# A change to a kernel

A Trainium2 kernel in Tile for eight cores. Each change is traced through the code before it is run; then its result is given, and at the end why.

## The inputs

From the reference program:

~~~python
D_MODEL = 1024
BATCH = 1
SEQ = 128
DEPTH = 2
DEC_BATCH = 1
DEC_SEQ = 128
PAST_LEN = 128
GRID_W = 64
N_EVEN = (DEPTH + 1) // 2
N_ODD = DEPTH // 2
POOL_WINDOWS = (2, 4, 8, 16)
POOL_GROUPS = 4
POOL_GROUP_DIM = D_MODEL // 8
POOL_DIM = POOL_GROUPS * POOL_GROUP_DIM
HEAD_DIM = 64
N_Q_HEADS = (D_MODEL // 2) // HEAD_DIM
N_KV_HEADS = 2
Q_PER_KV = N_Q_HEADS // N_KV_HEADS
Q_DIM = N_Q_HEADS * HEAD_DIM
KV_DIM = N_KV_HEADS * HEAD_DIM
ATTN_WINDOW = 128
ATTN_BLOCK = 128
ATTN_SCALE = HEAD_DIM ** -0.5
ROPE_BASE = 10000.0
ROPE_AXIS_DIM = HEAD_DIM // 2
IN_AB = POOL_DIM + Q_DIM + 2 * KV_DIM
MIX_AB = POOL_DIM + Q_DIM
CONV_DIM = D_MODEL
CONV_WIDTH = 31
N_GROUPS = 4
EXPERTS_PER_GROUP = 4
N_EXPERTS = N_GROUPS * EXPERTS_PER_GROUP
TOP_K_IN_GROUP = 2
EXPERT_HIDDEN = D_MODEL // 2
EPS = 1e-6
NEG_BIG = -1e30
kernel_name = "hybrid_pool_swa_conformer_hmoe_dit_step"
~~~

## The kernel

This version passes the check below. Parts that the changes do not touch are left out, as marked.

~~~python
import numpy as np
import ml_dtypes
from concourse import mybir
import concourse.bass as bass
BF = mybir.dt.bfloat16
F32 = mybir.dt.float32
I32 = mybir.dt.int32
A = mybir.AluOpType
AF = mybir.ActivationFunctionType
AX = mybir.AxisListType
ALL = ("core_a", "core_b", "hbm")
EPS = 1e-6
C = 64
def input_shard_spec():
    return {
        "c": (None, ALL),
        "c_ctx": (ALL,),
        "w_ada": (None, ALL, None),
        "cache_k": (None, None, None, "core_a", None),
        "cache_v": (None, None, None, "core_a", None),
        "pool_w": (None, ("core_a", "core_b"), None, "hbm"),
        "pool_scale": (None, ALL),
# ... lines 23 to 32 left out
    def tab(p):
        ang = p[:, None].astype(np.float32) * inv[None, :].astype(np.float32)
        ang = np.concatenate([ang, ang], axis=-1)
        return np.cos(ang), np.sin(ang)
    cr, sr = tab(n // 64)
    cc, sc = tab(n % 64)
# ... lines 39 to 56 left out
def kernel(tc, ins, outs):
    nc = tc.nc
    E = mybir.EngineType
    pid = nc.partition_id()
    with tc.sbuf_pool(name="sb", bufs=1) as sb, tc.psum_pool(name="pp", bufs=1) as pp:
        with tc.manual_schedule(engines={E.PE, E.DVE, E.Activation, E.SP}):
            _body(tc, ins, outs, pid, sb, pp)
def _body(tc, ins, outs, pid, sb, pp):
    nc = tc.nc
    G = [list(range(8))]
    V, S, P, D = nc.vector, nc.scalar, nc.tensor, nc.sync
# ... lines 68 to 71 left out
    SYNC = mybir.DependencyInfo(mybir.DependencyClass.Sync, mybir.DependencyReason.DATA)
    def p1(dt=F32, cols=512):
        return pp.tile([128, cols], dt, name="p1", tag="p1", bufs=8)
    def T(shape, dt, name, tag=None, bufs=1):
        return sb.tile(shape, dt, name=name, tag=tag or name, bufs=bufs)
    def B4(shape, name):
        return sb.tile(shape, BF, name=name, tag="b4", bufs=5)
    stream = []
    gates, held = {}, []
    def big(out, in_, lag=4, gate=None):
        i = D.dma_start(out=out, in_=in_)
        if len(stream) >= lag:
            tc.add_manual_dep(i.ins, stream[-lag].ins.name, SYNC, reason="throttle")
        if gate:
            held.append((i, gate))
        stream.append(i)
    def exchange(out, in_, pat, sizes=None, form="repeat"):
        with tc.collective(replica_groups=G, shared_outs=[out], sems=1) as cc:
            inc = cc.remote_dma_broadcast_einops(out, in_, remote_sem=cc.sems[0], sizes=sizes, **{form: pat})
            cc.wait_inc(cc.sems[0], inc, acquire=[out])
    LN_SET, SILU_SET = "natural_log_exp_and_others", "silu_and_others"
    S.preload_act_table_set("exp_and_others")
    cs_raw = T([128, 2], BF, "cs_raw")
    D.dma_start(out=cs_raw[:, 0:1], in_=ins["c_ctx"][:].unsqueeze(1))
    S.dma_start(out=cs_raw[:, 1:2], in_=ins["c"][:].rearrange("o p -> p o"))
    wada = [T([128, 6144], BF, "wada0", tag="wada")]
    xtok = B4([128, 2, 1024], "xtok")
    big(wada[0][:, 0:1024], ins["w_ada"][0, :, 0:1024], 99)
    big(wada[0][:, 1024:2048], ins["w_ada"][0, :, 1024:2048], 99)
# ... lines 101 to 104 left out
    identb, umat = cb[:, 0:128], cb[:, 128:256]
    bada = T([128, 2, 6, 8], BF, "bada")
# ... lines 107 to 109 left out
    wz = T([128, 8, 320], BF, "wz", tag="wz")
    wkv = T([128, 8, 256], BF, "wkv")
    w_in = ins["w_in_ab"][0].rearrange("(p k) f -> p k f", k=8)
    ckt = T([128, 64], BF, "ckt")
# ... lines 114 to 117 left out
    sinkb = T([1, 1], BF, "sinkb")
# ... lines 119 to 140 left out
    D.dma_start(out=scraw[0:64, :], in_=ins["pool_scale"][0].unsqueeze(1))
    big(wo[64:128], ins["w_out_ab"][0, bass.ds(pid * 64 + 512, 64), :])
    small = [
        lambda: D.dma_start(out=xown[0:16, :], in_=ins["x_prompt"][0, bass.ds(pid * 16, 16), :]),
        lambda: D.dma_start(out=xown[16:32, :], in_=ins["x_sample"][0, bass.ds(pid * 16, 16), :]),
        lambda: D.dma_start(out=gvec[:, 2:4], in_=ins["norm_ffn_g"].rearrange("l (p j) -> p l j", j=8)),
        lambda: D.dma_start(out=rraw[:, 0, 0], in_=ins["router_grp"][0].rearrange("(p k) e -> p (k e)", k=8)),
        lambda: D.dma_start(out=rraw[:, 0, 1:5], in_=ins["router_exp"][0].rearrange("g (p k) e -> p g (k e)", k=8)),
    ]
    w1t, w3t, w2t = {}, {}, {}
    def load_moe(l):
        w1t[l] = T([128, 2, 8, 512], BF, f"moe_w1_{l}")
        w3t[l] = T([128, 2, 8, 512], BF, f"moe_w3_{l}")
        w2t[l] = T([128, 2, 4, 1024], BF, f"moe_w2_{l}")
        for e in range(2):
            for nm, t in (("moe_w1", w1t[l]), ("moe_w3", w3t[l])):
                for q in range(4):
                    big(t[:, e, 2 * q:2 * q + 2], ins[nm][l, e].rearrange("(p k) f -> p k f", k=8)[:, 2 * q:2 * q + 2])
                    if small:
                        small.pop(0)()
        for q in range(4):
            for e in range(2):
                big(w2t[l][:, e, q], ins["moe_w2"][l, e].rearrange("(k p) n -> p k n", p=128)[:, q])
    load_moe(0)
    vrow = T([50, 128], BF, "vrow")
    D.dma_start(out=vrow[16:47, :], in_=ins["conv_dw"][0])
    D.dma_start(out=vrow[0:8, :], in_=ins["conv_ln_g"][0].rearrange("(k p) -> k p", p=128))
    D.dma_start(out=vrow[8:16, :], in_=ins["conv_ln_b"][0].rearrange("(k p) -> k p", p=128))
    D.dma_start(out=vrow[47:48, :], in_=ins["conv_dw_b"][:])
    D.dma_start(out=vrow[48:50, :], in_=ins["conv_b1"][0].rearrange("(h c) -> h c", h=2)[:, bass.ds(pid * 128, 128)])
    D.dma_start(out=bada[:, 1], in_=ins["b_ada"][1].rearrange("(c p j) -> p c j", c=6, j=8))
    wada.append(T([128, 6144], BF, "wada1", tag="wada"))
    for q in range(6):
# ... lines 174 to 184 left out
    load_moe(1)
    def warm(n):
        pw = p1()
        for _ in range(n):
            P.matmul(pw[:], lhsT=onesw[:, 0:128], rhs=onesw[:], start=True, stop=True)
# ... lines 190 to 197 left out
    def bc16(ap):
        return ap.rearrange("p j s -> p (j s)").unsqueeze(2).broadcast_to([128, ap.shape[1] * 2, 16])
    def v3(ap):
        return ap.rearrange("p j (s t) -> p (j s) t", s=2)
    def bcj(ap, n=8):
        return ap.unsqueeze(1).broadcast_to([128, n, 32])
    def rs_lnexp(out, in_, parts, scale=1.0):
        S.activation(out, in_, AF.Ln, bias=epst[0:parts, 0:1], scale=scale)
        S.activation(out, out, AF.Exp, scale=-0.5)
# ... lines 207 to 210 left out
    V.scalar_tensor_tensor(out=csf[:], in0=th_c[:], scalar=1.0, in1=cs_raw[:], op0=A.add, op1=A.mult)
    cs = T([128, 2], BF, "cs")
    V.tensor_scalar(out=cs[:], in0=csf[:], scalar1=0.5, scalar2=None, op0=A.mult)
    mods = T([128, 2, 6, 8, 2], F32, "mods")
    class Mod:
        def __init__(self, l, c0, c1, nm):
            self.l, self.c0, self.c1, self.nm, self.n = l, c0, c1, nm, (c1 - c0) * 16
        def mm(self):
            l, c0, n = self.l, self.c0, self.n
            self.pm = p1()
            wv = wada[l][:].rearrange("k (c p j) -> k c j p", c=6, j=8)
            for ci in range(c0, self.c1):
                for j in range(8):
                    i = (ci - c0) * 8 + j
                    P.matmul(self.pm[:, 2 * i:2 * i + 2], lhsT=wv[:, ci, j, :], rhs=cs[:], start=True, stop=True)
            part = T([128, n], F32, self.nm + "_part")
            gates[self.nm] = V.tensor_copy(part[:], self.pm[:, 0:n])
            self.allp = T([128, 9, n], F32, self.nm + "_all", tag="mall", bufs=1)
            V.tensor_copy(self.allp[:, 8].rearrange("p (c s) -> p c s", s=2),
                          bada[:, l, c0:self.c1].rearrange("p c j -> p (c j)").unsqueeze(2).broadcast_to([128, n // 2, 2]))
            exchange(self.allp[:, 0:8], part[:], "R p f -> S p R f")
        def red(self):
            V.tensor_reduce(out=mods[:, self.l, self.c0:self.c1].rearrange("p c j s -> p (c j s)"),
                            in_=self.allp[:].rearrange("p r f -> p f r"), axis=AX.X, op=A.add)
    def scale_of(l, chunk, gi, nm):
        t = T([128, 8, 2], F32, nm)
        V.scalar_tensor_tensor(out=t[:], in0=mods[:, l, chunk], scalar=1.0,
                               in1=gvec[:, gi].unsqueeze(2).broadcast_to([128, 8, 2]), op0=A.add, op1=A.mult)
        return t
    m0a, m0g, m0b, m1a, m1b = Mod(0, 0, 2, "m0a"), Mod(0, 2, 3, "m0g"), Mod(0, 3, 6, "m0b"), Mod(1, 0, 2, "m1a"), Mod(1, 2, 6, "m1b")
    m0a.mm()
    warm(5)
    ssq = T([128, 2], F32, "ssq")
    junk = B4([128, 2, 1024], "junk")
    rst0 = T([128, 2], F32, "rst0")
    xn = B4([128, 2, 1024], "xn")
    S.activation(junk[:, 0], xtok[:, 0], AF.Square, accum_out=ssq[:, 0:1])
    V.scalar_tensor_tensor(out=junk[:, 1], in0=xtok[:, 1], scalar=1.0, in1=xtok[:, 1], op0=A.mult, op1=A.mult, accum_out=ssq[:, 1:2])
    pst = []
    for s in range(2):
        rs_lnexp(rst0[:, s:s + 1], ssq[:, s:s + 1], 128, 1.0 / 1024)
        V.tensor_scalar(out=xn[:, s], in0=xtok[:, s], scalar1=rst0[:, s:s + 1], scalar2=None, op0=A.mult)
        pst.append([p1(BF, 512), p1(BF, 512)])
        xv = xn[:, s].rearrange("t (p j) -> t j p", j=8)
        for j in range(8):
            P.transpose(pst[s][j // 4][:, (j % 4) * 128:(j % 4 + 1) * 128], xv[:, j, :], identb)
    V.tensor_copy(wz[:, :, 64:192].rearrange("p k (x d) -> p k x d", x=2),
                  wkv[:].rearrange("p k (x h d) -> p k x h d", x=2, h=2)[:, :, :, bass.ds(pid // 4, 1), :].rearrange("p k x o d -> p k x (o d)"))
    wrot = T([128, 8, 128], BF, "wrot", tag="t2", bufs=3)
    zv = wz[:, :, 0:128].rearrange("p k (b h d) -> p k b h d", h=2, d=16)
    rv = wrot[:].rearrange("p k (b h d) -> p k b h d", h=2, d=16)
    V.tensor_scalar(out=rv[:, :, :, 0, :], in0=zv[:, :, :, 1, :], scalar1=-1.0, scalar2=None, op0=A.mult)
    V.tensor_copy(rv[:, :, :, 1, :], zv[:, :, :, 0, :])
    psc = p1(BF, 1024)
    P.transpose(psc[0:64, 0:128], ckt[:], identb)
    kcT = T([64, 128], BF, "kcT")
    S.copy(kcT[:], psc[0:64, 0:128])
    ones1 = T([1, 128], F32, "ones1")
    V.memset(ones1[:], 1.0)
    sink1 = T([1, 1], F32, "sink1")
    S.copy(sink1[:], sinkb[:])
    m0a.red()
    A1 = scale_of(0, 1, 0, "A1")
    hT = B4([128, 2, 8, 128], "hT")
    psqk, psva = [p1(), None], [p1(), None]
    for s in range(2):
        for jj, j in enumerate((0, 4, 1, 5, 2, 6, 3, 7)):
            o, i = hT[:, s, j], pst[s][j // 4][:, (j % 4) * 128:(j % 4 + 1) * 128]
            if j >= 4:
                S.activation(o, i, AF.Identity, scale=A1[:, j, s:s + 1], bias=mods[:, 0, 0, j, s:s + 1])
            else:
                V.tensor_scalar(out=o, in0=i, scalar1=A1[:, j, s:s + 1], scalar2=mods[:, 0, 0, j, s:s + 1], op0=A.mult, op1=A.add)
            if s == 1 and jj == 0:
                psqk[1], psva[1], psrot = p1(), p1(), p1()
            f, l = jj == 0, jj == 7
            P.matmul(psqk[s][:, 0:128], lhsT=wz[:, j, 0:128], rhs=o, start=f, stop=l)
            if s == 1:
                P.matmul(psrot[:, 0:128], lhsT=wrot[:, j, :], rhs=o, start=f, stop=l)
            P.matmul(psva[s][:, 0:192], lhsT=o, rhs=wz[:, j, 128:320], start=f, stop=l)
    qT = T([64, 2, 128], BF, "qT")
    kT = T([64, 2, 128], BF, "kT")
    r1 = T([128, 128], F32, "r1")
    r2 = T([128, 128], F32, "r2")
    atok = T([128, 2, 128], BF, "atok")
    vtok = T([128, 2, 64], BF, "vtok")
    S.mul(qT[:, 0], psqk[0][0:64, 0:128], 0.125)
    S.copy(kT[:, 0], psqk[0][64:128, 0:128])
    S.copy(atok[:, 0], psva[0][:, 64:192])
    S.copy(vtok[:, 0], psva[0][:, 0:64])
    V.tensor_tensor(out=r1[:], in0=psqk[1][:, 0:128], in1=cosT, op=A.mult)
    V.tensor_tensor(out=r2[:], in0=psrot[:, 0:128], in1=sinT, op=A.mult)
    V.tensor_tensor(out=qT[:, 1], in0=r1[0:64, :], in1=r2[0:64, :], op=A.add)
    V.tensor_tensor(out=kT[:, 1], in0=r1[64:128, :], in1=r2[64:128, :], op=A.add)
# ... lines 304 to 308 left out
    P.matmul(pss[1][:, 0:128], lhsT=qT[:, 1], rhs=kT[:, 1], start=True, stop=True)
    nm = T([128, 2], F32, "nm")
    pr = T([128, 386], F32, "pr", tag="t2", bufs=3)
    den = T([128, 2], F32, "den")
    rden = T([128, 2], F32, "rden")
    prn = T([128, 384], BF, "prn")
    V.reduce_max(out=nm[:, 0:1], in_=pss[0][:, 0:129], axis=AX.X, negate=True)
    S.activation(pr[:, 0:129], pss[0][:, 0:129], AF.Exp, bias=nm[:, 0:1], accum_out=den[:, 0:1])
    V.reduce_max(out=nm[:, 1:2], in_=pss[1][:, 0:257], axis=AX.X, negate=True)
    S.activation(pr[:, 129:386], pss[1][:, 0:257], AF.Exp, bias=nm[:, 1:2], accum_out=den[:, 1:2])
    S.copy(atok[:, 1], psva[1][:, 64:192])
    S.copy(vtok[:, 1], psva[1][:, 0:64])
    m0g.mm()
    V.reciprocal(rden[:, 0:1], den[:, 0:1])
    V.tensor_scalar(out=prn[:, 0:128], in0=pr[:, 0:128], scalar1=rden[:, 0:1], scalar2=None, op0=A.mult)
    V.reciprocal(rden[:, 1:2], den[:, 1:2])
    V.tensor_scalar(out=prn[:, 128:384], in0=pr[:, 129:385], scalar1=rden[:, 1:2], scalar2=None, op0=A.mult)
    psp = p1()
    poolT = T([128, 256], BF, "poolT")
    pspt = [p1(BF, 1024), p1(BF, 1024)]
    pT = T([128, 384], BF, "pT")
    psy = [p1(), p1()]
    P.matmul(psp[:, 0:128], lhsT=atok[:, 0, :], rhs=mg[:], start=True, stop=True)
    P.matmul(psp[:, 128:256], lhsT=atok[:, 1, :], rhs=mg[:], start=True, stop=True)
    P.transpose(pspt[0][:, 0:128], prn[:, 0:128], identb)
    S.copy(pT[:, 0:128], pspt[0][:, 0:128])
    S.copy(poolT[:], psp[:, 0:256])
    P.transpose(pspt[1][:, 0:128], prn[:, 128:256], identb)
    P.transpose(pspt[1][:, 128:256], prn[:, 256:384], identb)
    V.tensor_copy(pT[:, 128:384], pspt[1][:, 0:256])
    P.matmul(psy[0][64:128, 0:128], lhsT=vtok[:, 0, :], rhs=pT[:, 0:128], start=True, stop=True)
    P.matmul(psy[0][0:64, 0:128], lhsT=wpool[:], rhs=poolT[:, 0:128], start=True, stop=True)
    P.matmul(psy[1][0:64, 0:128], lhsT=wpool[:], rhs=poolT[:, 128:256], start=True, stop=True)
    P.matmul(psy[1][64:128, 0:128], lhsT=vtok[:, 1, :], rhs=pT[:, 128:256], start=True, stop=False)
    P.matmul(psy[1][64:128, 0:128], lhsT=cvt[:], rhs=pT[:, 256:384], start=False, stop=True)
    scol = T([128, 1], F32, "scol")
    V.tensor_copy(scol[:], scraw[:])
    ysrc = T([128, 8, 32], BF, "ysrc")
    V.tensor_scalar(out=ysrc[:, :, 0:16], in0=psy[0][:, 0:128].rearrange("p (r t) -> p r t", t=16), scalar1=scol[:, 0:1], scalar2=None, op0=A.mult)
    S.mul(ysrc[:, :, 16:32], psy[1][:, 0:128].rearrange("p (r t) -> p r t", t=16), scol[:, 0:1])
    def exchange_sum(name, ysb):
        yr = B4([128, 8, 256], name)
        exchange(yr[:], ysb[:].rearrange("p r j t -> p r (j t)"), "R p S f -> S p R f", form="rearrange")
        return yr
    def psum_sum(yr):
        ps = p1()
        for r in range(8):
            P.matmul(ps[:, 0:256], lhsT=identb, rhs=yr[:, r, :], start=(r == 0), stop=(r == 7))
        return ps[:, 0:256].rearrange("p (j t) -> p j t", j=8)
    def combine(ysb, lhs, rhs, first=None):
        for q in range(2):
            pa, pb = p1(), p1()
            for h, ps in ((0, pa), (1, pb)):
                for j in range(4):
                    if first is not None:
                        first(ps[:, j * 128:(j + 1) * 128], q * 4 + j, h)
                    P.matmul(ps[:, j * 128:(j + 1) * 128], lhsT=lhs(q * 4 + j), rhs=rhs(q, h), start=(first is None), stop=True)
                src = ps[:].rearrange("p (j r t) -> p j r t", j=4, r=4)
                dst = ysb[:, 4 * h:4 * h + 4, q * 4:q * 4 + 4, :].rearrange("p r j t -> p j r t")
                (V.tensor_copy if h == 0 else S.copy)(dst, src)
    ysb0 = B4([128, 8, 8, 32], "ysb0")
    wov = wo[:].rearrange("p (n j) -> p j n", j=8)
    combine(ysb0, lambda j: wov[:, j, :], lambda q, h: ysrc[:, 4 * h:4 * h + 4, :].rearrange("p r t -> p (r t)"))
    yr0 = exchange_sum("yr0", ysb0)
    m0g.red()
    m0b.mm()
    psx = p1(BF, 1024)
    xov = xown[:].rearrange("t (p j) -> t j p", j=8)
    for j in range(8):
        P.transpose(psx[:, j * 32:(j + 1) * 32], xov[:, j, :], identb[0:32, 0:32])
    x0 = T([128, 8, 32], F32, "x0", tag="xres", bufs=3)
    S.copy(x0[:].rearrange("p j t -> p (j t)"), psx[:, 0:256])
    pskv = p1()
    for j in range(8):
        P.matmul(pskv[:, 0:256], lhsT=hT[:, 0, j], rhs=wkv[:, j, :], start=(j == 0), stop=(j == 7))
    kvo = T([128, 256], BF, "kvo")
    S.copy(kvo[:], pskv[:, 0:256])
    S.dma_start(out=outs[2][0, 0].rearrange("n h d -> n (h d)"), in_=kvo[:, 0:128])
    S.dma_start(out=outs[3][0, 0].rearrange("n h d -> n (h d)"), in_=kvo[:, 128:256])
    wrf = T([128, 2, 8, 20], F32, "wrf")
    def router_w(l):
        V.tensor_copy(wrf[:, l, :, 0:4], rraw[:, l, 0].rearrange("p (k e) -> p k e", k=8))
        V.tensor_copy(wrf[:, l, :, 4:20].rearrange("p k (g e) -> p g k e", g=4), rraw[:, l, 1:5].rearrange("p g (k e) -> p g k e", k=8))
    cB, AmL = {}, {}
    def router_bias(l):
        AmL[l] = scale_of(l, 4, 2 + l, f"Am{l}")
        bb = T([128, 8, 32], F32, "bb", tag="tmp1k", bufs=3)
        V.tensor_copy(v3(bb[:]), bc16(mods[:, l, 3]))
        pb = p1()
        for j in range(8):
            P.matmul(pb[0:32, 0:20], lhsT=bb[:, j, :], rhs=wrf[:, l, j, :], start=(j == 0), stop=(j == 7))
        cB[l] = T([32, 20], F32, f"cB{l}")
        V.tensor_copy(cB[l][:], pb[0:32, 0:20])
    router_w(0)
    iotam = T([128, 256], F32, "iotam", tag="cf")
    V.tensor_scalar(out=iotam[:], in0=cb[:, 256:512], scalar1=-1000.0, scalar2=None, op0=A.add)
    def residual(x, ps, gate, nm):
        t = T([128, 8, 32], F32, nm + "_t", tag="res_t")
        y = T([128, 8, 32], F32, nm, tag="xres", bufs=3)
        V.tensor_tensor(out=v3(t[:]), in0=v3(ps), in1=bc16(gate), op=A.mult)
        V.tensor_tensor(out=y[:], in0=t[:], in1=x, op=A.add)
        return y
    def square(x):
        sq = T([128, 8, 32], BF, "sq", tag="sq")
        S.activation(sq[:], x, AF.Square)
        return sq
    def rstd_bc(sq):
        ps = p1()
        for j in range(8):
            P.matmul(ps[:, 0:32], lhsT=ones_mean[:], rhs=sq[:, j, :], start=(j == 0), stop=(j == 7))
        return ps[:, 0:32]
    def rstd_tok(sq):
        ps = p1()
        for j in range(8):
            P.matmul(ps[0:32, 0:1], lhsT=sq[:, j, :], rhs=ones_mean[:, 0:1], start=(j == 0), stop=(j == 7))
        return ps[0:32, 0:1]
    m0b.red()
    router_bias(0)
    x1 = residual(x0[:], psum_sum(yr0), mods[:, 0, 2], "x1")
    def moe(l, x, xname, fill_ag, fill_e0, fill_e1, fill_ex):
        n_ = "f"
        Bm = mods[:, l, 3]
        sq = square(x[:])
        xa = T([128, 8, 32], F32, n_ + "xa", tag="tmp1k", bufs=3)
        V.tensor_tensor(out=v3(xa[:]), in0=v3(x[:]), in1=bc16(AmL[l][:]), op=A.mult)
        pv, pb = rstd_tok(sq), rstd_bc(sq)
# ... lines 435 to 437 left out
        rt = T([32, 1], F32, n_ + "rt")
        rb = T([128, 32], F32, n_ + "rb")
        S.activation(rt[:], pv, AF.Ln, bias=epst[0:32, 0:1])
        S.activation(rb[:], pb, AF.Ln, bias=epst[:, 0:1])
# ... lines 442 to 446 left out
        def hpart(q, step):
            sl = slice(4 * q, 4 * q + 4)
            if step == 0:
                V.tensor_tensor(out=hx[:, sl], in0=xa[:, sl], in1=bcj(rb[:], 4), op=A.mult)
            else:
                V.tensor_tensor(out=v3(h[:, sl]), in0=v3(hx[:, sl]), in1=bc16(Bm[:, sl]), op=A.add)
                for j in range(4 * q, 4 * q + 4):
                    P.transpose(pt[q][0:32, (j - 4 * q) * 128:(j - 4 * q + 1) * 128], h[:, j, :], identb)
        lg = T([32, 20], F32, n_ + "lg")
        V.scalar_tensor_tensor(out=lg[:], in0=pr_[0:32, 0:20], scalar=rt[:, 0:1], in1=cB[l][:], op0=A.mult, op1=A.add)
        hpart(0, 0)
        gm = T([32, 2], F32, n_ + "gm")
        V.reduce_max(out=gm[:, 0:1], in_=lg[:, 0:4], axis=AX.X)
        V.reduce_max(out=gm[:, 1:2], in_=lg[:, 0:4], axis=AX.X, negate=True)
        hpart(0, 1)
        pay = T([32, 18], F32, n_ + "pay")
# ... lines 463 to 465 left out
        V.tensor_scalar(out=pen[:], in0=lg[:, 0:4], scalar1=gm[:, 0:1], scalar2=1.0, op0=A.is_equal, op1=A.subtract)
        hpart(1, 0)
        em = T([32, 16], F32, n_ + "em")
        V.scalar_tensor_tensor(out=em[:].rearrange("p (g e) -> p g e", g=4), in0=pen[:].unsqueeze(2).broadcast_to([32, 4, 4]), scalar=1e30,
                               in1=lg[:, 4:20].rearrange("p (g e) -> p g e", g=4), op0=A.mult, op1=A.add)
        hpart(1, 1)
        nv = T([32, 1], F32, n_ + "nv")
        V.reduce_max(out=nv[:], in_=em[:], axis=AX.X, negate=True)
        t8 = T([32, 8], F32, n_ + "t8")
        V.max(out=t8[:], in_=em[:])
        ee = T([32, 16], F32, n_ + "ee")
        S.activation(ee[:], em[:], AF.Exp, bias=nv[:, 0:1])
        hsrc = T([32, 1024], BF, n_ + "hsrc", tag="t2", bufs=3)
        S.copy(hsrc[:, 0:512], pt[0][0:32, :])
        V.scalar_tensor_tensor(out=pay[:, 0:16], in0=em[:], scalar=t8[:, 1:2], in1=ee[:], op0=A.is_ge, op1=A.mult, accum_out=pay[:, 16:17])
        V.tensor_copy(hsrc[:, 512:1024], pt[1][0:32, :])
        S.preload_act_table_set(SILU_SET)
        htok = B4([128, 2, 1024], "htok")
        gat = T([128, 2, 18], F32, "gat")
        pat = "R (s t) f -> S (R t) s f"
        with tc.collective(replica_groups=G, shared_outs=[htok[:], gat[:]], sems=2) as cc:
            i2 = cc.remote_dma_broadcast_einops(gat[:], pay[:], remote_sem=cc.sems[1], repeat=pat, sizes=dict(s=2, t=16))
            i1 = cc.remote_dma_broadcast_einops(htok[:], hsrc[:], remote_sem=cc.sems[0], repeat=pat, sizes=dict(s=2, t=16))
            cc.wait_inc(cc.sems[1], i2, acquire=[gat[:]])
            cc.wait_inc(cc.sems[0], i1, acquire=[htok[:]])
        fill_ag()
        warm(5)
        mk = T([128, 2, 2], BF, n_ + "mk")
        V.tensor_scalar(out=mk[:], in0=gat[:, :, bass.ds(pid * 2, 2)], scalar1=0.0, scalar2=None, op0=A.is_gt)
        psn = p1()
        P.matmul(psn[:, 0:2], lhsT=umat, rhs=mk[:, 0], start=True, stop=True)
        P.matmul(psn[:, 2:4], lhsT=umat, rhs=mk[:, 1], start=True, stop=False)
        P.matmul(psn[:, 2:4], lhsT=ones_b, rhs=mk[:, 0], start=False, stop=True)
        P.matmul(psn[:, 4:6], lhsT=ones_b, rhs=mk[:, 0], start=True, stop=False)
        P.matmul(psn[:, 4:6], lhsT=ones_b, rhs=mk[:, 1], start=False, stop=True)
        pos = T([128, 6], F32, n_ + "pos")
        V.tensor_copy(pos[:], psn[:, 0:6])
        sel0 = T([128, 4, C], BF, n_ + "sel")
        V.tensor_tensor(out=sel0[:], in0=iotam[:, 0:C].unsqueeze(1).broadcast_to([128, 4, C]),
                        in1=pos[:, 0:4].unsqueeze(2).broadcast_to([128, 4, C]), op=A.is_equal)
        g2 = T([128, 2, 2], F32, n_ + "g2")
        gd = T([128, 2], F32, n_ + "gd")
        V.tensor_tensor(out=gd[:], in0=gat[:, :, 16], in1=gat[:, :, 17], op=A.mult)
        V.reciprocal(gd[:], gd[:])
        V.tensor_tensor(out=g2[:], in0=gat[:, :, bass.ds(pid * 2, 2)], in1=gd[:].unsqueeze(2).broadcast_to([128, 2, 2]), op=A.mult)
        ov = T([1, 4], F32, n_ + "ov")
        unit_t = T([1, 16], I32, n_ + "unit")
        V.tensor_scalar(out=unit_t[:, 13:15], in0=pos[0:1, 4:6], scalar1=float(C), scalar2=None, op0=A.is_gt)
        V.tensor_scalar(out=ov[:, 0:2], in0=pos[0:1, 4:6], scalar1=2.0 * C, scalar2=None, op0=A.is_gt)
        V.scalar_tensor_tensor(out=ov[:, 2:4], in0=pos[0:1, 4:6], scalar=3.0 * C, in1=ov[:, 0:2], op0=A.is_gt, op1=A.add)
        ue = T([1, 6], F32, n_ + "ue")
        uo = T([1, 6], F32, n_ + "uo")
        V.tensor_scalar(out=ue[:], in0=cb[0:1, 256:262], scalar1=ov[:, 2:3], scalar2=None, op0=A.is_ge)
        V.tensor_copy(unit_t[:, 0:6], ue[:])
        V.tensor_scalar(out=uo[:], in0=ue[:], scalar1=ov[:, 2:3], scalar2=-2.0, op0=A.mult, op1=A.add)
        V.tensor_tensor(out=uo[:], in0=cb[0:1, 256:262], in1=uo[:], op=A.subtract)
        V.tensor_scalar(out=unit_t[:, 6:12], in0=uo[:], scalar1=float(C), scalar2=None, op0=A.mult)
        V.tensor_tensor(out=unit_t[:, 12:13], in0=ov[:, 2:3], in1=ov[:, 3:4], op=A.add)
        selg0 = T([128, 4, C], BF, n_ + "selg")
        V.tensor_tensor(out=selg0[:], in0=sel0[:], in1=g2[:].rearrange("p s e -> p (s e)").unsqueeze(2).broadcast_to([128, 4, C]), op=A.mult)
        ysb = B4([128, 8, 8, 32], "ysb")
# ... lines 527 to 529 left out
        for q in range(2):
            for j in range(4):
                jj = 4 * q + j
                for s in range(2):
                    P.matmul(ph[q][:, j * 128:(j + 1) * 128], lhsT=htok[:, s, jj * 128:(jj + 1) * 128], rhs=sv[:, s], start=(s == 0), stop=(s == 1))
            (V.tensor_copy if q == 0 else S.copy)(hs[:, 4 * q:4 * q + 4].rearrange("p j c -> p (j c)"), ph[q][:])
        aT = T([128, 2, 4, C], BF, n_ + "aT")
        phg, phu = [p1(), p1()], [p1(), p1()]
        for e in range(2):
            for ps, w in ((phg[e], w1t), (phu[e], w3t)):
                for ft in range(4):
                    for j in range(8):
                        P.matmul(ps[:, ft * C:(ft + 1) * C], lhsT=w[l][:, e, j, ft * 128:(ft + 1) * 128], rhs=hs[:, j, e * C:(e + 1) * C], start=(j == 0), stop=(j == 7))
            u = T([128, 4 * C], F32, n_ + "u", bufs=2)
            S.activation(u[:], phg[e][:, 0:4 * C], AF.Silu)
            (fill_e0, fill_e1)[e]()
            V.tensor_tensor(out=aT[:, e].rearrange("p f c -> p (f c)"), in0=u[:], in1=phu[e][:, 0:4 * C], op=A.mult)
            if e == 0:
                pst_ = p1(BF, 1024)
                gv = selg0[:].rearrange("p (s e) c -> p s (e c)", s=2)
                for s in range(2):
                    P.transpose(pst_[:, s * 128:(s + 1) * 128], gv[:, s], identb)
                sgT = T([128, 8, 2, 16], BF, n_ + "sgT")
                S.copy(sgT[:].rearrange("p r s t -> p s r t"), pst_[:, 0:256].rearrange("p (s r t) -> p s r t", s=2, r=8))
        py = [p1(), p1()]
        yo = T([128, 1024], BF, n_ + "yo", tag="t2", bufs=3)
        w2v = w2t[l][:].rearrange("p e f (n j) -> p e f j n", j=8)
        for h_ in range(2):
# ... lines 558 to 564 left out
        def tok(t, h):
            return t[:, 4 * h:4 * h + 4].rearrange("p r s t -> p (r s t)")
        combine(ysb, lambda j: yo[:, j * 128:(j + 1) * 128], lambda q, h: tok(sgT, h))
        def flex(e, iv=None):
# ... lines 569 to 572 left out
            else:
                EN = mybir.EngineType
# ... lines 575 to 622 left out
            for q in range(2):
                r = slice(q * hi, q * hi + C)
                for h in range(2):
                    for j in range(4):
                        jj = 4 * q + j
                        P.matmul(pc[q, h][:, j * 128:(j + 1) * 128], lhsT=yof[r, jj * 128:(jj + 1) * 128], rhs=tok(sgf[r], h), start=False, stop=(j == 3))
                    dst = ysb[:, 4 * h:4 * h + 4, q * 4:q * 4 + 4, :].rearrange("p r j t -> p j r t")
                    (V.tensor_copy if h == 0 else S.copy)(dst, pc[q, h][:].rearrange("p (j r t) -> p j r t", j=4, r=4))
        for e in range(2):
            with tc.If(nc.values_load(unit_t[0:1, 13 + e:14 + e], min_val=0, max_val=1) > 0):
                flex(e)
        nun = nc.values_load(unit_t[0:1, 12:13], min_val=0, max_val=4)
        with tc.If(nun > 0):
            with tc.For_i(0, nun, 1) as iv:
                flex(None, iv)
        S.preload_act_table_set(LN_SET)
        yr = exchange_sum("yr", ysb)
        fill_ex()
        return residual(x[:], psum_sum(yr), mods[:, l, 5], xname)
    diag = T([128, 31, 128], BF, "diag")
    upad = T([128, 2, 160], BF, "upad")
    vc = T([128, 50], F32, "vc")
    lng, lnb, dw, dwb, b1u = vc[:, 0:8], vc[:, 8:16], vc[:, 16:47], vc[:, 47:48], vc[:, 48:49]
    b1g = T([128, 1], F32, "b1g")
    def conv_prep():
        psv = p1(BF, 1024)
        P.transpose(psv[:, 0:50], vrow[:], identb[0:50, 0:50])
        V.tensor_copy(vc[:], psv[:, 0:50])
        V.tensor_scalar(out=b1g[:], in0=vc[:, 49:50], scalar1=0.5, scalar2=None, op0=A.mult)
        V.memset(upad[:], 0.0)
    def mkdiag(a, b):
        for k in range(a, b):
            V.tensor_scalar(out=diag[:, k], in0=identb, scalar1=dw[:, k:k + 1], scalar2=0.5, op0=A.mult, op1=A.mult)
    gb = T([128, 8, 2], F32, "gb")
    A3h = []
    def l1_prep():
        m1a.mm()
        m1a.red()
        A3h.append(scale_of(1, 1, 1, "A3"))
    def nop():
        pass
    def e0_fill():
        conv_prep()
        mkdiag(0, 10)
    x2 = moe(0, x1, "x2", nop, e0_fill, lambda: mkdiag(10, 20), l1_prep)
    sq = square(x2[:])
    xa = T([128, 8, 32], F32, "cxa", tag="tmp1k", bufs=3)
    V.tensor_tensor(out=v3(xa[:]), in0=v3(x2[:]), in1=bc16(A3h[0][:]), op=A.mult)
    rb = T([128, 32], F32, "crb")
    rs_lnexp(rb[:], rstd_bc(sq), 128)
    S.preload_act_table_set(SILU_SET)
    h3 = T([128, 8, 32], BF, "h3", tag="hh")
    V.tensor_tensor(out=xa[:], in0=xa[:], in1=bcj(rb[:]), op=A.mult)
    V.tensor_tensor(out=v3(h3[:]), in0=v3(xa[:]), in1=bc16(mods[:, 1, 0]), op=A.add)
    hall = B4([128, 8, 256], "hall")
    exchange(hall[:], h3[:].rearrange("p j t -> p (j t)"), "R p f -> S p R f")
    m1b.mm()
    mkdiag(20, 31)
    hv = hall[:].rearrange("p r (j t) -> p r j t", j=8)
    psu, psg = p1(), p1()
    for j in range(8):
        P.matmul(psg[:, 0:256], lhsT=wc1[:, j, 1, :], rhs=hv[:, :, j, :], start=(j == 0), stop=(j == 7))
    for j in range(8):
        P.matmul(psu[:, 0:256], lhsT=wc1[:, j, 0, :], rhs=hv[:, :, j, :], start=(j == 0), stop=(j == 7))
    thg = T([128, 256], F32, "thg", tag="tmp1k", bufs=3)
    S.activation(thg[:], psg[:, 0:256], AF.Tanh, scale=0.5, bias=b1g[:, 0:1])
    S.preload_act_table_set(LN_SET)
    V.tensor_scalar(out=thg[:], in0=thg[:], scalar1=1.0, scalar2=None, op0=A.add)
    for s in range(2):
        i1 = thg[:].rearrange("p (r s t) -> p s r t", r=8, s=2)[:, s]
        i0 = psu[:, 0:256].rearrange("p (r s t) -> p s r t", r=8, s=2)[:, s]
        V.scalar_tensor_tensor(out=upad[:, s, 15:143].rearrange("p (r t) -> p r t", r=8), in0=i0, scalar=b1u, in1=i1, op0=A.add, op1=A.mult)
    psd = p1()
    for k in range(31):
        P.matmul(psd[:, 0:256], lhsT=diag[:, k], rhs=upad[:, :, k:k + 128], start=(k == 0), stop=(k == 30))
    usrc = T([128, 8, 32], BF, "usrc")
    for s in range(2):
        o = usrc[:, :, s * 16:(s + 1) * 16]
        i = psd[:, s * 128:(s + 1) * 128].rearrange("p (r t) -> p r t", t=16)
        if s == 0:
            V.tensor_scalar(out=o, in0=i, scalar1=dwb, scalar2=None, op0=A.add)
        else:
            S.activation(o, i, AF.Identity, bias=dwb)
    ua = T([128, 8, 32], BF, "ua")
    exchange(ua[:], usrc[:], "R p S f -> S p R f", form="rearrange")
    m1b.red()
    V.tensor_tensor(out=gb[:], in0=mods[:, 1, 2], in1=gvec[:, 5].unsqueeze(2).broadcast_to([128, 8, 2]), op=A.mult)
    x2b = T([128, 8, 32], F32, "x2b", tag="xres", bufs=3)
    V.tensor_tensor(out=v3(x2b[:]), in0=v3(x2[:]), in1=bc16(gb[:]), op=A.add)
    psm = p1()
    for r in range(8):
        P.matmul(psm[:, 0:32], lhsT=ones_mean[:], rhs=ua[:, r, :], start=(r == 0), stop=(r == 7))
    d = T([128, 8, 32], F32, "d", tag="tmp1k", bufs=3)
    V.tensor_tensor(out=d[:], in0=ua[:], in1=bcj(psm[:, 0:32]), op=A.subtract)
    sq = square(d[:])
    V.tensor_tensor(out=d[:], in0=d[:], in1=lng.unsqueeze(2).broadcast_to([128, 8, 32]), op=A.mult)
    rl = T([128, 32], F32, "rl")
    rs_lnexp(rl[:], rstd_bc(sq), 128)
    S.preload_act_table_set(SILU_SET)
    vs = T([128, 8, 32], BF, "vs")
    for q in range(2):
        sl = slice(4 * q, 4 * q + 4)
        V.tensor_tensor(out=d[:, sl], in0=d[:, sl], in1=bcj(rl[:], 4), op=A.mult)
        V.tensor_tensor(out=d[:, sl], in0=d[:, sl], in1=lnb[:, sl].unsqueeze(2).broadcast_to([128, 4, 32]), op=A.add)
        S.activation(vs[:, sl], d[:, sl], AF.Silu)
    S.preload_act_table_set(LN_SET)
    router_w(1)
    psw = p1()
    wcv = wc2[:].rearrange("p r (n j) -> p r j n", j=8)
    for j in range(8):
        for r in range(8):
            P.matmul(psw[:, j * 32:(j + 1) * 32], lhsT=wcv[:, r, j, :], rhs=vs[:, r, :], start=(r == 0), stop=(r == 7))
    router_bias(1)
    x3 = residual(x2b[:], psw[:, 0:256].rearrange("p (j t) -> p j t", j=8), mods[:, 1, 2], "x3")
    x4 = moe(1, x3, "x4", nop, nop, nop, nop)
    sq = square(x4[:])
    yf = T([128, 8, 32], F32, "yf", tag="tmp1k", bufs=3)
    V.tensor_tensor(out=yf[:], in0=x4[:], in1=gvec[:, 4].unsqueeze(2).broadcast_to([128, 8, 32]), op=A.mult)
    identf = T([128, 128], F32, "identf")
    V.tensor_copy(identf[:], identb)
    pv = rstd_tok(sq)
    pf = [p1(), p1()]
    for j in range(8):
        P.transpose(pf[j // 4][0:32, (j % 4) * 128:(j % 4 + 1) * 128], yf[:, j, :], identf[:])
    rf = T([32, 1], F32, "rf")
    rs_lnexp(rf[:], pv, 32)
    fsrc = T([32, 128, 8], BF, "fsrc", tag="t2", bufs=3)
    fall = B4([128, 2, 1024], "fall")
    for a in range(2):
        for h in range(2):
            q = h if a == 0 else 1 - h
            o = fsrc[:, 64 * h:64 * h + 64, 4 * q:4 * q + 4].rearrange("t p j -> t j p")
            i = pf[q][0:32, :].rearrange("t (j p) -> t j p", j=4)[:, :, 64 * h:64 * h + 64]
            if h == 0:
                V.tensor_scalar(out=o, in0=i, scalar1=rf[:, 0:1], scalar2=None, op0=A.mult)
            else:
                S.mul(o, i, rf[:, 0:1])
    exchange(fall[:], fsrc[:].rearrange("t p j -> t (p j)"), "R (s t) f -> S (R t) s f", sizes=dict(s=2, t=16))
    nc.sync.dma_start(out=outs[0][0], in_=fall[:, 0])
    nc.scalar.dma_start(out=outs[1][0], in_=fall[:, 1])
    for i, g in held:
        tc.add_manual_dep(i.ins, gates[g].ins.name, SYNC, reason="hold")
~~~

## The check

Each version is built for the chip and then run in the instruction-level simulator with its race detector on. The run must end, and the outputs must be finite and agree with the reference within bounds. A version can fail by a data race, a semaphore race, a deadlock, NaN or inf, wrong values, a read of memory that it has not written, or a refusal by the build. The simulator fills memory that was never written with NaN and refuses most reads of bytes that still belong to an earlier tile. Tile gives a tile its slot at its first write; tiles of one tag take their slots in the order in which the code first writes them, while other ready work may be reordered; a deadlock over slots is found when the kernel is built.

## Change 1, to the kernel above

~~~diff
--- before.py
+++ after.py
@@ -75,7 +75,7 @@
     def T(shape, dt, name, tag=None, bufs=1):
         return sb.tile(shape, dt, name=name, tag=tag or name, bufs=bufs)
     def B4(shape, name):
-        return sb.tile(shape, BF, name=name, tag="b4", bufs=5)
+        return sb.tile(shape, BF, name=name, tag="b4", bufs=3)
     stream = []
     gates, held = {}, []
     def big(out, in_, lag=4, gate=None):
@@ -85,10 +85,23 @@
         if gate:
             held.append((i, gate))
         stream.append(i)
-    def exchange(out, in_, pat, sizes=None, form="repeat"):
-        with tc.collective(replica_groups=G, shared_outs=[out], sems=1) as cc:
-            inc = cc.remote_dma_broadcast_einops(out, in_, remote_sem=cc.sems[0], sizes=sizes, **{form: pat})
-            cc.wait_inc(cc.sems[0], inc, acquire=[out])
+    block = {}
+    def open_block(outs_, n):
+        block["ctx"] = tc.collective(replica_groups=G, shared_outs=outs_, sems=n)
+        block["cc"] = block["ctx"].__enter__()
+        block["k"] = 0
+    def close_block():
+        block["ctx"].__exit__(None, None, None)
+    def exchange(out, in_, pat, sizes=None, form="repeat", wait=True):
+        cc = block["cc"]
+        sem = cc.sems[block["k"]]
+        block["k"] += 1
+        inc = cc.remote_dma_broadcast_einops(out, in_, remote_sem=sem, sizes=sizes, **{form: pat})
+        if not wait:
+            return lambda: cc.wait_inc(sem, inc, acquire=[out])
+        cc.wait_inc(sem, inc, acquire=[out])
+    def RB(shape, name, tag, dt=BF):
+        return sb.tile(shape, dt, name=name, tag=tag, bufs=1)
     LN_SET, SILU_SET = "natural_log_exp_and_others", "silu_and_others"
     S.preload_act_table_set("exp_and_others")
     cs_raw = T([128, 2], BF, "cs_raw")
@@ -151,13 +164,16 @@
     def load_moe(l):
         w1t[l] = T([128, 2, 8, 512], BF, f"moe_w1_{l}")
         w3t[l] = T([128, 2, 8, 512], BF, f"moe_w3_{l}")
-        w2t[l] = T([128, 2, 4, 1024], BF, f"moe_w2_{l}")
         for e in range(2):
             for nm, t in (("moe_w1", w1t[l]), ("moe_w3", w3t[l])):
                 for q in range(4):
                     big(t[:, e, 2 * q:2 * q + 2], ins[nm][l, e].rearrange("(p k) f -> p k f", k=8)[:, 2 * q:2 * q + 2])
                     if small:
                         small.pop(0)()
+        if l == 0:
+            load_w2(0)
+    def load_w2(l):
+        w2t[l] = T([128, 2, 4, 1024], BF, f"moe_w2_{l}", tag="moe_w2")
         for q in range(4):
             for e in range(2):
                 big(w2t[l][:, e, q], ins["moe_w2"][l, e].rearrange("(k p) n -> p k n", p=128)[:, q])
@@ -215,6 +231,11 @@
     class Mod:
         def __init__(self, l, c0, c1, nm):
             self.l, self.c0, self.c1, self.nm, self.n = l, c0, c1, nm, (c1 - c0) * 16
+            self.allp = RB([128, 9, self.n], nm + "_all", "mall" + nm[-1], F32)
+            self.out = self.allp[:, 0:8]
+        def bias(self):
+            V.tensor_copy(self.allp[:, 8].rearrange("p (c s) -> p c s", s=2),
+                          bada[:, self.l, self.c0:self.c1].rearrange("p c j -> p (c j)").unsqueeze(2).broadcast_to([128, self.n // 2, 2]))
         def mm(self):
             l, c0, n = self.l, self.c0, self.n
             self.pm = p1()
@@ -225,10 +246,7 @@
                     P.matmul(self.pm[:, 2 * i:2 * i + 2], lhsT=wv[:, ci, j, :], rhs=cs[:], start=True, stop=True)
             part = T([128, n], F32, self.nm + "_part")
             gates[self.nm] = V.tensor_copy(part[:], self.pm[:, 0:n])
-            self.allp = T([128, 9, n], F32, self.nm + "_all", tag="mall", bufs=1)
-            V.tensor_copy(self.allp[:, 8].rearrange("p (c s) -> p c s", s=2),
-                          bada[:, l, c0:self.c1].rearrange("p c j -> p (c j)").unsqueeze(2).broadcast_to([128, n // 2, 2]))
-            exchange(self.allp[:, 0:8], part[:], "R p f -> S p R f")
+            exchange(self.out, part[:], "R p f -> S p R f")
         def red(self):
             V.tensor_reduce(out=mods[:, self.l, self.c0:self.c1].rearrange("p c j s -> p (c j s)"),
                             in_=self.allp[:].rearrange("p r f -> p f r"), axis=AX.X, op=A.add)
@@ -237,8 +255,13 @@
         V.scalar_tensor_tensor(out=t[:], in0=mods[:, l, chunk], scalar=1.0,
                                in1=gvec[:, gi].unsqueeze(2).broadcast_to([128, 8, 2]), op0=A.add, op1=A.mult)
         return t
-    m0a, m0g, m0b, m1a, m1b = Mod(0, 0, 2, "m0a"), Mod(0, 2, 3, "m0g"), Mod(0, 3, 6, "m0b"), Mod(1, 0, 2, "m1a"), Mod(1, 2, 6, "m1b")
+    m0a, m0g, m0b = Mod(0, 0, 2, "m0a"), Mod(0, 2, 3, "m0g"), Mod(0, 3, 6, "m0b")
+    yr0 = RB([128, 8, 256], "yr0", "ra")
+    htok0 = RB([128, 2, 1024], "htok0", "rb")
+    gat0 = RB([128, 2, 18], "gat0", "gat", F32)
+    open_block([m0a.out, m0g.out, yr0[:], m0b.out, htok0[:], gat0[:]], 6)
     m0a.mm()
+    m0a.bias()
     warm(5)
     ssq = T([128, 2], F32, "ssq")
     junk = B4([128, 2, 1024], "junk")
@@ -254,21 +277,12 @@
         xv = xn[:, s].rearrange("t (p j) -> t j p", j=8)
         for j in range(8):
             P.transpose(pst[s][j // 4][:, (j % 4) * 128:(j % 4 + 1) * 128], xv[:, j, :], identb)
-    V.tensor_copy(wz[:, :, 64:192].rearrange("p k (x d) -> p k x d", x=2),
-                  wkv[:].rearrange("p k (x h d) -> p k x h d", x=2, h=2)[:, :, :, bass.ds(pid // 4, 1), :].rearrange("p k x o d -> p k x (o d)"))
+    S.copy(wz[:, :, 64:192].rearrange("p k (x d) -> p k x d", x=2),
+           wkv[:].rearrange("p k (x h d) -> p k x h d", x=2, h=2)[:, :, :, bass.ds(pid // 4, 1), :].rearrange("p k x o d -> p k x (o d)"))
     wrot = T([128, 8, 128], BF, "wrot", tag="t2", bufs=3)
     zv = wz[:, :, 0:128].rearrange("p k (b h d) -> p k b h d", h=2, d=16)
     rv = wrot[:].rearrange("p k (b h d) -> p k b h d", h=2, d=16)
-    V.tensor_scalar(out=rv[:, :, :, 0, :], in0=zv[:, :, :, 1, :], scalar1=-1.0, scalar2=None, op0=A.mult)
-    V.tensor_copy(rv[:, :, :, 1, :], zv[:, :, :, 0, :])
-    psc = p1(BF, 1024)
-    P.transpose(psc[0:64, 0:128], ckt[:], identb)
-    kcT = T([64, 128], BF, "kcT")
-    S.copy(kcT[:], psc[0:64, 0:128])
-    ones1 = T([1, 128], F32, "ones1")
-    V.memset(ones1[:], 1.0)
-    sink1 = T([1, 1], F32, "sink1")
-    S.copy(sink1[:], sinkb[:])
+    warm(2)
     m0a.red()
     A1 = scale_of(0, 1, 0, "A1")
     hT = B4([128, 2, 8, 128], "hT")
@@ -281,12 +295,22 @@
             else:
                 V.tensor_scalar(out=o, in0=i, scalar1=A1[:, j, s:s + 1], scalar2=mods[:, 0, 0, j, s:s + 1], op0=A.mult, op1=A.add)
             if s == 1 and jj == 0:
+                V.tensor_scalar(out=rv[:, :, :, 0, :], in0=zv[:, :, :, 1, :], scalar1=-1.0, scalar2=None, op0=A.mult)
+                V.tensor_copy(rv[:, :, :, 1, :], zv[:, :, :, 0, :])
                 psqk[1], psva[1], psrot = p1(), p1(), p1()
             f, l = jj == 0, jj == 7
             P.matmul(psqk[s][:, 0:128], lhsT=wz[:, j, 0:128], rhs=o, start=f, stop=l)
             if s == 1:
                 P.matmul(psrot[:, 0:128], lhsT=wrot[:, j, :], rhs=o, start=f, stop=l)
             P.matmul(psva[s][:, 0:192], lhsT=o, rhs=wz[:, j, 128:320], start=f, stop=l)
+    psc = p1(BF, 1024)
+    P.transpose(psc[0:64, 0:128], ckt[:], identb)
+    kcT = T([64, 128], BF, "kcT")
+    S.copy(kcT[:], psc[0:64, 0:128])
+    ones1 = T([1, 128], F32, "ones1")
+    V.memset(ones1[:], 1.0)
+    sink1 = T([1, 1], F32, "sink1")
+    S.copy(sink1[:], sinkb[:])
     qT = T([64, 2, 128], BF, "qT")
     kT = T([64, 2, 128], BF, "kT")
     r1 = T([128, 128], F32, "r1")
@@ -319,6 +343,7 @@
     S.copy(atok[:, 1], psva[1][:, 64:192])
     S.copy(vtok[:, 1], psva[1][:, 0:64])
     m0g.mm()
+    m0g.bias()
     V.reciprocal(rden[:, 0:1], den[:, 0:1])
     V.tensor_scalar(out=prn[:, 0:128], in0=pr[:, 0:128], scalar1=rden[:, 0:1], scalar2=None, op0=A.mult)
     V.reciprocal(rden[:, 1:2], den[:, 1:2])
@@ -346,10 +371,8 @@
     ysrc = T([128, 8, 32], BF, "ysrc")
     V.tensor_scalar(out=ysrc[:, :, 0:16], in0=psy[0][:, 0:128].rearrange("p (r t) -> p r t", t=16), scalar1=scol[:, 0:1], scalar2=None, op0=A.mult)
     S.mul(ysrc[:, :, 16:32], psy[1][:, 0:128].rearrange("p (r t) -> p r t", t=16), scol[:, 0:1])
-    def exchange_sum(name, ysb):
-        yr = B4([128, 8, 256], name)
+    def exchange_sum(yr, ysb):
         exchange(yr[:], ysb[:].rearrange("p r j t -> p r (j t)"), "R p S f -> S p R f", form="rearrange")
-        return yr
     def psum_sum(yr):
         ps = p1()
         for r in range(8):
@@ -369,9 +392,10 @@
     ysb0 = B4([128, 8, 8, 32], "ysb0")
     wov = wo[:].rearrange("p (n j) -> p j n", j=8)
     combine(ysb0, lambda j: wov[:, j, :], lambda q, h: ysrc[:, 4 * h:4 * h + 4, :].rearrange("p r t -> p (r t)"))
-    yr0 = exchange_sum("yr0", ysb0)
+    exchange_sum(yr0, ysb0)
     m0g.red()
     m0b.mm()
+    m0b.bias()
     psx = p1(BF, 1024)
     xov = xown[:].rearrange("t (p j) -> t j p", j=8)
     for j in range(8):
@@ -425,7 +449,7 @@
     m0b.red()
     router_bias(0)
     x1 = residual(x0[:], psum_sum(yr0), mods[:, 0, 2], "x1")
-    def moe(l, x, xname, fill_ag, fill_e0, fill_e1, fill_ex):
+    def moe(l, x, xname, htok, gat, fill_ag, next_block, fill_e0, fill_a0, fill_e1, fill_ex):
         n_ = "f"
         Bm = mods[:, l, 3]
         sq = square(x[:])
@@ -480,14 +504,10 @@
         V.scalar_tensor_tensor(out=pay[:, 0:16], in0=em[:], scalar=t8[:, 1:2], in1=ee[:], op0=A.is_ge, op1=A.mult, accum_out=pay[:, 16:17])
         V.tensor_copy(hsrc[:, 512:1024], pt[1][0:32, :])
         S.preload_act_table_set(SILU_SET)
-        htok = B4([128, 2, 1024], "htok")
-        gat = T([128, 2, 18], F32, "gat")
         pat = "R (s t) f -> S (R t) s f"
-        with tc.collective(replica_groups=G, shared_outs=[htok[:], gat[:]], sems=2) as cc:
-            i2 = cc.remote_dma_broadcast_einops(gat[:], pay[:], remote_sem=cc.sems[1], repeat=pat, sizes=dict(s=2, t=16))
-            i1 = cc.remote_dma_broadcast_einops(htok[:], hsrc[:], remote_sem=cc.sems[0], repeat=pat, sizes=dict(s=2, t=16))
-            cc.wait_inc(cc.sems[1], i2, acquire=[gat[:]])
-            cc.wait_inc(cc.sems[0], i1, acquire=[htok[:]])
+        exchange(gat[:], pay[:], pat, sizes=dict(s=2, t=16))
+        exchange(htok[:], hsrc[:], pat, sizes=dict(s=2, t=16))
+        yr = next_block()
         fill_ag()
         warm(5)
         mk = T([128, 2, 2], BF, n_ + "mk")
@@ -541,6 +561,8 @@
                     for j in range(8):
                         P.matmul(ps[:, ft * C:(ft + 1) * C], lhsT=w[l][:, e, j, ft * 128:(ft + 1) * 128], rhs=hs[:, j, e * C:(e + 1) * C], start=(j == 0), stop=(j == 7))
             u = T([128, 4 * C], F32, n_ + "u", bufs=2)
+            if e == 0:
+                fill_a0()
             S.activation(u[:], phg[e][:, 0:4 * C], AF.Silu)
             (fill_e0, fill_e1)[e]()
             V.tensor_tensor(out=aT[:, e].rearrange("p f c -> p (f c)"), in0=u[:], in1=phu[e][:, 0:4 * C], op=A.mult)
@@ -636,7 +658,7 @@
             with tc.For_i(0, nun, 1) as iv:
                 flex(None, iv)
         S.preload_act_table_set(LN_SET)
-        yr = exchange_sum("yr", ysb)
+        exchange_sum(yr, ysb)
         fill_ex()
         return residual(x[:], psum_sum(yr), mods[:, l, 5], xname)
     diag = T([128, 31, 128], BF, "diag")
@@ -644,27 +666,39 @@
     vc = T([128, 50], F32, "vc")
     lng, lnb, dw, dwb, b1u = vc[:, 0:8], vc[:, 8:16], vc[:, 16:47], vc[:, 47:48], vc[:, 48:49]
     b1g = T([128, 1], F32, "b1g")
+    dwh = T([128, 31], F32, "dwh")
     def conv_prep():
         psv = p1(BF, 1024)
         P.transpose(psv[:, 0:50], vrow[:], identb[0:50, 0:50])
         V.tensor_copy(vc[:], psv[:, 0:50])
         V.tensor_scalar(out=b1g[:], in0=vc[:, 49:50], scalar1=0.5, scalar2=None, op0=A.mult)
+        V.tensor_scalar(out=dwh[:], in0=dw, scalar1=0.5, scalar2=None, op0=A.mult)
         V.memset(upad[:], 0.0)
-    def mkdiag(a, b):
+    def mkdiag(a, b, act=False):
         for k in range(a, b):
+            if act:
+                S.mul(diag[:, k], identb, dwh[:, k:k + 1])
+                continue
             V.tensor_scalar(out=diag[:, k], in0=identb, scalar1=dw[:, k:k + 1], scalar2=0.5, op0=A.mult, op1=A.mult)
     gb = T([128, 8, 2], F32, "gb")
     A3h = []
     def l1_prep():
+        m1a = m1[0]
         m1a.mm()
+        m1a.bias()
         m1a.red()
         A3h.append(scale_of(1, 1, 1, "A3"))
     def nop():
         pass
-    def e0_fill():
-        conv_prep()
-        mkdiag(0, 10)
-    x2 = moe(0, x1, "x2", nop, e0_fill, lambda: mkdiag(10, 20), l1_prep)
+    def block2():
+        close_block()
+        m1.extend([Mod(1, 0, 2, "m1a"), Mod(1, 2, 6, "m1b")])
+        ex.extend([RB([128, 8, 256], "yr1", "rc"), RB([128, 8, 256], "hall", "rd"), T([128, 8, 32], BF, "ua")])
+        open_block([ex[0][:], m1[0].out, m1[1].out, ex[1][:], ex[2][:]], 5)
+        return ex[0]
+    m1, ex = [], []
+    x2 = moe(0, x1, "x2", htok0, gat0, conv_prep, block2, lambda: mkdiag(0, 11), lambda: mkdiag(11, 17, True), lambda: mkdiag(17, 22), lambda: l1_prep())
+    load_w2(1)
     sq = square(x2[:])
     xa = T([128, 8, 32], F32, "cxa", tag="tmp1k", bufs=3)
     V.tensor_tensor(out=v3(xa[:]), in0=v3(x2[:]), in1=bc16(A3h[0][:]), op=A.mult)
@@ -674,10 +708,11 @@
     h3 = T([128, 8, 32], BF, "h3", tag="hh")
     V.tensor_tensor(out=xa[:], in0=xa[:], in1=bcj(rb[:]), op=A.mult)
     V.tensor_tensor(out=v3(h3[:]), in0=v3(xa[:]), in1=bc16(mods[:, 1, 0]), op=A.add)
-    hall = B4([128, 8, 256], "hall")
+    m1b, hall, ua = m1[1], ex[1], ex[2]
     exchange(hall[:], h3[:].rearrange("p j t -> p (j t)"), "R p f -> S p R f")
     m1b.mm()
-    mkdiag(20, 31)
+    m1b.bias()
+    mkdiag(22, 31)
     hv = hall[:].rearrange("p r (j t) -> p r j t", j=8)
     psu, psg = p1(), p1()
     for j in range(8):
@@ -703,8 +738,13 @@
             V.tensor_scalar(out=o, in0=i, scalar1=dwb, scalar2=None, op0=A.add)
         else:
             S.activation(o, i, AF.Identity, bias=dwb)
-    ua = T([128, 8, 32], BF, "ua")
     exchange(ua[:], usrc[:], "R p S f -> S p R f", form="rearrange")
+    close_block()
+    htok1 = RB([128, 2, 1024], "htok1", "ra")
+    gat1 = RB([128, 2, 18], "gat1", "gat", F32)
+    yr2 = RB([128, 8, 256], "yr2", "rb")
+    fall = RB([128, 2, 1024], "fall", "rc")
+    open_block([htok1[:], gat1[:], yr2[:], fall[:]], 4)
     m1b.red()
     V.tensor_tensor(out=gb[:], in0=mods[:, 1, 2], in1=gvec[:, 5].unsqueeze(2).broadcast_to([128, 8, 2]), op=A.mult)
     x2b = T([128, 8, 32], F32, "x2b", tag="xres", bufs=3)
@@ -734,7 +774,7 @@
             P.matmul(psw[:, j * 32:(j + 1) * 32], lhsT=wcv[:, r, j, :], rhs=vs[:, r, :], start=(r == 0), stop=(r == 7))
     router_bias(1)
     x3 = residual(x2b[:], psw[:, 0:256].rearrange("p (j t) -> p j t", j=8), mods[:, 1, 2], "x3")
-    x4 = moe(1, x3, "x4", nop, nop, nop, nop)
+    x4 = moe(1, x3, "x4", htok1, gat1, nop, lambda: yr2, nop, nop, nop, nop)
     sq = square(x4[:])
     yf = T([128, 8, 32], F32, "yf", tag="tmp1k", bufs=3)
     V.tensor_tensor(out=yf[:], in0=x4[:], in1=gvec[:, 4].unsqueeze(2).broadcast_to([128, 8, 32]), op=A.mult)
@@ -747,7 +787,6 @@
     rf = T([32, 1], F32, "rf")
     rs_lnexp(rf[:], pv, 32)
     fsrc = T([32, 128, 8], BF, "fsrc", tag="t2", bufs=3)
-    fall = B4([128, 2, 1024], "fall")
     for a in range(2):
         for h in range(2):
             q = h if a == 0 else 1 - h
@@ -758,6 +797,7 @@
             else:
                 S.mul(o, i, rf[:, 0:1])
     exchange(fall[:], fsrc[:].rearrange("t p j -> t (p j)"), "R (s t) f -> S (R t) s f", sizes=dict(s=2, t=16))
+    close_block()
     nc.sync.dma_start(out=outs[0][0], in_=fall[:, 0])
     nc.scalar.dma_start(out=outs[1][0], in_=fall[:, 1])
     for i, g in held:
~~~

### Trace

1. Hunks in order.
- `B4`: tag "b4" goes from 5 slots to 3.
- `exchange` now draws one semaphore from an open block. `open_block`, `close_block` and `RB` (1 slot per tag) are new.
- `load_w2` is split out; `w2t` moves to one tag "moe_w2" with one slot.
- `Mod` makes `allp` at construction, tag "mall"+last letter; `bias()` is split from `mm()`.
- Block 1 opens with 6 outs. The `wz` copy moves from V to S, `warm(2)` is added, the `wrot` writes move to s=1, jj=0, and the `psc`, `kcT`, `ones1`, `sink1` group moves behind the loop.
- `exchange_sum` takes its destination. `moe` takes `htok`, `gat` and more callbacks; gat and htok are exchanged one after the other.
- `dwh` and the `act` form of `mkdiag` are new; `block2` opens 5 outs; `load_w2(1)` follows the first `moe`.
- Block 3 has 4 outs on tags "ra", "gat", "rb", "rc"; a last `close_block` follows `fall`.

2. Tag "b4" with 3 slots. Printed first writes are xtok, junk, xn, hT, ysb0, ysb, ysb. hT and ysb0 take the places of xtok, whose last readers are the xn multiplies and the squares, all before hT, and of junk, which nobody reads later. The first ysb takes xn, last read by the transposes into `pst`. The second ysb takes hT, last read by the `pskv` matmuls before either moe. yr0, htok, yr, hall and fall have left the tag. No two tiles wait on each other. Lines 527-529 and part of flex are left out, so a further B4 there cannot be ruled on.

3. Semaphore index against `sems`. Block 1: m0a k=0, m0g k=1, yr0 k=2, m0b k=3, gat0 k=4, htok0 k=5, six of six. `block2` closes it and sets k=0. Then yr1 is 0, m1a is 1 (`fill_ex` follows `exchange_sum`), hall 2, m1b 3, ua 4, five of five. Block 3: gat1 0, htok1 1, yr2 2, fall 3, four of four. Each semaphore meets one `wait_inc` for one broadcast, so within a block no foreign increment can meet a wait. Every core follows this same order, so sending and waiting in turn for gat and then htok forms no ring.

4. Can a peer write an out that is still in use? A block announces its outs once, at its opening.
- Block 1 outs sit on first users of "malla", "mallg", "mallb", "ra", "rb" and "gat", so nothing older lives there.
- Block 2: m1a shares "malla" with m0a, whose last reader is `m0a.red()` long before. m1b shares "mallb" with m0b, last read by `m0b.red()` before `moe`. yr1, hall and ua are first users.
- Block 3: htok1 replaces yr0, read by `psum_sum(yr0)` for x1. gat1 replaces gat0 and yr2 replaces htok0, both last read inside the first `moe`. fall replaces yr1, read by the residual that makes x2.

All those readers precede the opening in the code. Each earlier owner's block is also closed first: block 1 in `block2`, block 2 by the `close_block()` after ua. No slot waits for a block still open.

5. `allp` sizes and row 8. "mallb" must hold 9*48 floats for m0b and 9*64 for m1b, and the slot takes the larger. `red` reads rows 0 to 8. Rows 0:8 come from the exchange; row 8 comes from `bias()`. Calls: m0a, m0g and m0b each have one after `mm`, m1a in `l1_prep`, m1b after `m1b.mm()`. All five precede their `red`. Row 8 is disjoint from `self.out`, so a remote write does not meet it. The `part` tiles are still written before their send.

6. The `wz` copy on S. The pattern is 128 partitions by 8, 2, 64, the same three free dimensions as V used, bf16 SBUF to SBUF, which ScalarE may read and write. The offset `bass.ds(pid // 4, 1)` is now needed on ScalarE; `pid` is the value already used on other queues. `rv` reads wz columns 0:128, of which 64:128 come from this copy; Tile tracks that read. At s=1, jj=0 the two V writes of `rv` stand before the first `psrot` matmul reads `wrot[:, 0]`. The s=0 trip never touches `wrot`. In tag "t2", wrot is still first written before pr.

7. PSUM slots, 8 of them. At s=0: four `pst`, psqk[0], psva[0], and the `warm(2)` tile, 7. At s=1 three more are wanted; `pst[0]` has been read out and the warm tile has no reader, so 2+2+3=7. After the loop, `psc` makes 8 at most, and `pst[1]` frees as its V and S reads end. No later PE work is needed for those reads, so PE cannot wait on itself. kcT, ones1 and sink1 are still written before the score matmuls; the lines 304-308 that use them are left out, but they stand after the moved group.

8. `moe` arguments. The call gives fill_ag=conv_prep, next_block=block2, fill_e0=mkdiag(0,11), fill_a0=mkdiag(11,17,True), fill_e1=mkdiag(17,22), fill_ex=l1_prep. In the second call the `lambda: yr2` sits at next_block and four nops follow. `fill_a0` runs before `fill_e0`, but `conv_prep` has already written vc, dwh and upad. diag: 11..16 first, 0..10, 17..21, then 22..30, all 31 before `psd`. `S.mul(diag[:, k], identb, dwh[:, k:k+1])` takes a [128,1] F32 scale, as ScalarE allows, and halving is exact. The Trainium skill's page on ScalarE tables says copy and identity are filler in every set, so the Silu set serves it. m1 and ex are bound before the call; `block2` fills them before `l1_prep` reads m1[0].

9. `w2t`. `load_w2(0)` runs in `load_moe(0)`, the name being bound by then. `load_w2(1)` is written after the first moe, flex loop included, so its DMAs wait for the release of w2t[0]. The second moe reads w2t[1] only after these loads. Its first trip throttles on `stream[-4]`, a DMA before the If and For blocks; it is earlier on the same queue, so no cycle arises. SP has nothing afterwards that the first moe needs.

10. Control flow inside an open block. `tc.If` and `tc.For_i` of flex now stand between the opening of block 2 and its first exchange, and in block 3 between htok1 and yr2. Does a loop's semaphore reset reach `cc.sems`? No printed line puts an exchange inside the loop, so no wait or send is repeated. A peer's yr1 increment can arrive during the loop, and it is consumed after it. The Trainium skill does not say how the builder treats this. It remains the open point, without a line that shows a failure.

11. Space: "b4" loses 8 KiB, moe_w2 loses 16 KiB, "ra" to "rd" add 16 KiB, and the mall tags about 1.7 KiB. The total falls. The names ra to rd clash with no printed tag, since the moe tiles carry the prefix "f".

12. Weighing: no certain fault was found. The riskiest new access is the remote write into a reused slot, such as htok1 over yr0; the third `open_block`, which announces htok1 with `psum_sum(yr0)` long past, closes it. Remaining doubt lies in long-lived blocks around control flow. The forecast is that this version passes.

Verdict before the run: it passes the check (chance of passing: 72 in 100).

### Result

The version passed the check.

## Why change 1 passed

A near version deadlocked:

~~~text
concourse.bass_interp.DeadlockException: Deadlock detected!
Tile moe_w2_1_220 (needed by I-237, InstDMACopy from kernel.py::82) is waiting for a slot of tag 'moe_w2' of pool 'sb' (bufs=1); all of that tag's slots are held by moe_w2_0_158.
If the tiles on a line above must be live at the same time, raise bufs= for their tag or give some of them another tag.
Core 0, ins I-238, InstDMACopy from kernel.py::82 deadlocked waiting for instruction I-237, InstDMACopy from kernel.py::82 to start in instruction I-238
Core 0, ins I-239, InstDMACopy from kernel.py::82 deadlocked waiting for instruction I-238, InstDMACopy from kernel.py::82 to start in instruction I-239
[cut]
~~~

From that version to this one:

~~~diff
--- before.py
+++ after.py
@@ -165,5 +165,4 @@
         w1t[l] = T([128, 2, 8, 512], BF, f"moe_w1_{l}")
         w3t[l] = T([128, 2, 8, 512], BF, f"moe_w3_{l}")
-        w2t[l] = T([128, 2, 4, 1024], BF, f"moe_w2_{l}", tag="moe_w2")
         for e in range(2):
             for nm, t in (("moe_w1", w1t[l]), ("moe_w3", w3t[l])):
@@ -172,4 +171,8 @@
                     if small:
                         small.pop(0)()
+        if l == 0:
+            load_w2(0)
+    def load_w2(l):
+        w2t[l] = T([128, 2, 4, 1024], BF, f"moe_w2_{l}", tag="moe_w2")
         for q in range(4):
             for e in range(2):
@@ -696,4 +699,5 @@
     m1, ex = [], []
     x2 = moe(0, x1, "x2", htok0, gat0, conv_prep, block2, lambda: mkdiag(0, 11), lambda: mkdiag(11, 17, True), lambda: mkdiag(17, 22), lambda: l1_prep())
+    load_w2(1)
     sq = square(x2[:])
     xa = T([128, 8, 32], F32, "cxa", tag="tmp1k", bufs=3)
~~~

The easiest place to break is the one-slot tag in `w2t[l] = T([128, 2, 4, 1024], BF, f"moe_w2_{l}", tag="moe_w2")`. Layer 1's weights cannot be written until every reader of layer 0's is done, and those readers are in the first `moe`. SP is under `manual_schedule`, so a DMA on it that waits for a slot holds all SP work behind it.

The near version had the tile and its loads inside `load_moe`, so `load_moe(1)` put them on SP before any of the first `moe`. Its message shows this: `moe_w2_1_220`, needed by I-237, waits while `moe_w2_0_158` holds the slot, and I-238 and I-239 queue behind I-237. The edge from the first `moe` back to SP is cut from the message; likely it is SP's share of the `tc.If`/`tc.For_i` control flow or of left-out flex lines.

Here `if l == 0: load_w2(0)` keeps only layer 0 early, and `load_w2(1)` is written after `x2 = moe(0, ...)`, so the release no longer depends on work behind the load. In the kernel before the change each layer's tile had its own tag by default, which protected the early load.

The rule that a tile waits for its tag's slot comes from the message; the order comes from the code.

On a chip. No chip run of this version is shown, and a pass in the simulator leaves that open.

The trace in hindsight. The forecast was right. Step 9 decided it: the load is "written after the first moe", though the trace does not say that the early position would deadlock, and step 12 ranks another access first. Step 3's "sending and waiting in turn" is false: by default `cc.wait_inc` executes nothing and holds no engine; later reads and writes of the acquired buffer wait. Its conclusion stands. The recounts agree: 6, 5 and 4 semaphores, 31 diag slices, minus 8 and 16 KiB, plus 16 and about 1.7 KiB. Steps 2 and 7 rest partly on left-out lines (527-529, 304-308, flex). The pass settles, for the build and for the paths that ran in the simulator, step 10's doubt about control flow inside an open block and step 2's about further B4 tiles.

To carry over. When two tiles that had their own buffers are put on one single-slot tag, check that the second tile's load is written, on its in-order queue, after everything that the first tile's readers need from that queue.
